# A change to a kernel

A Trainium2 kernel in raw Bass. Each change is traced through the code before it is run; then its result is given, and at the end why.

## The inputs

From the reference program:

~~~python
D_MODEL = 1024
BATCH = 1
SEQ = 512
DEPTH = 4
CTX_LEN = 256
GRID_W = 64
N_MIXERS = 3
EPS = 1e-6
GDN_HEAD_DIM = 128
GDN_QK_HEADS = D_MODEL // GDN_HEAD_DIM
GDN_V_HEADS = 2 * GDN_QK_HEADS
GDN_KEY_DIM = GDN_QK_HEADS * GDN_HEAD_DIM
GDN_VAL_DIM = GDN_V_HEADS * GDN_HEAD_DIM
GDN_CONV_DIM = 2 * GDN_KEY_DIM + GDN_VAL_DIM
GDN_IN_DIM = GDN_CONV_DIM + GDN_VAL_DIM + 4 * GDN_V_HEADS
GDN_CONV_WIDTH = 4
GDN_CHUNK = 64
LRU_WIDTH = D_MODEL
LRU_BLOCKS = 8
LRU_BLOCK = LRU_WIDTH // LRU_BLOCKS
LRU_CONV_WIDTH = 4
LRU_C = 8.0
ATT_HEAD_DIM = 64
ATT_Q_HEADS = D_MODEL // ATT_HEAD_DIM
ATT_KV_HEADS = ATT_Q_HEADS // 4
ATT_GROUP = ATT_Q_HEADS // ATT_KV_HEADS
ATT_Q_DIM = ATT_Q_HEADS * ATT_HEAD_DIM
ATT_KV_DIM = ATT_KV_HEADS * ATT_HEAD_DIM
ATT_IN_DIM = 2 * ATT_Q_DIM + 2 * ATT_KV_DIM
ATT_WINDOW = 128
ATT_BLOCK = 128
ROPE_BASE = 10000.0
N_GDN_LAYERS = (DEPTH + 2) // 3
N_LRU_LAYERS = (DEPTH + 1) // 3
N_ATT_LAYERS = DEPTH // 3
~~~

The reference program's inputs, by name, type and shape:

~~~text
x: float32 [1, 512, 1024]
c: float32 [1, 1024]
ctx: float32 [1, 256, 1024]
c_ctx: float32 [1024]
ada_w: float32 [4, 1024, 3072]
ada_b: float32 [4, 3072]
norm_pre: float32 [4, 1024]
norm_post: float32 [4, 1024]
gdn_w_in: float32 [2, 1024, 6208]
gdn_conv_w: float32 [2, 4, 4096]
gdn_a_log: float32 [2, 2, 16]
gdn_dt_bias: float32 [2, 2, 16]
gdn_g_norm: float32 [2, 128]
gdn_w_out: float32 [2, 2048, 1024]
lru_w_in: float32 [1, 1024, 2048]
lru_conv_w: float32 [1, 4, 1024]
lru_conv_b: float32 [1, 1024]
lru_w_ra: float32 [1, 2, 8, 128, 128]
lru_b_ra: float32 [1, 2, 1024]
lru_w_ri: float32 [1, 2, 8, 128, 128]
lru_b_ri: float32 [1, 2, 1024]
lru_lam: float32 [1, 2, 1024]
lru_w_out: float32 [1, 1024, 1024]
att_w_in: float32 [1, 1024, 2560]
att_sinks: float32 [1, 16]
att_w_out: float32 [1, 1024, 1024]
~~~

## The kernel

This version passes the check below. Parts that the changes do not touch are left out, as marked.

~~~python
from contextlib import ExitStack
import numpy as np
import concourse.bass as bass
from concourse import mybir
F32 = mybir.dt.float32
U32 = mybir.dt.uint32
BF16 = mybir.dt.bfloat16
ACT = mybir.ActivationFunctionType
ALU = mybir.AluOpType
AX = mybir.AxisListType
ds = bass.ds
D = 1024
P = 128
KD = D // P
SEQ, CTX = 512, 256
T = CTX + SEQ
NT = T // P
CT = CTX // P
DEPTH = 4
EPS = 1e-6
PARTS = ((0, CTX), (CTX, T))
# ... lines 22 to 24 left out
LRU_N = 8
AKV, AGRP, AHD, WIN = 4, 4, 64, 128
# ... lines 27 to 60 left out
class Sig:
    def __init__(self, env, name, per=1, step=1, loops=1):
        if name not in env.counted:
            sem = env.ctx.enter_context(env.nc.semaphore(name))
            env.counted[name] = [sem, per * step]
            env.raised.append((sem, per * step))
        entry = env.counted[name]
        self.sem, self.base = entry
        self.per, self.step, self.n = per, step, 0
        entry[1] += loops * per * step
    def at(self, h, k=None):
        k = self.per if k is None else k
        return h * (self.per * self.step) + (self.base + k * self.step)
    def next(self, h):
        self.n = self.n % self.per + 1
        return self.at(h, self.n)
def hold(env, eng):
    eng.sem_inc(env.held, 1)
# ... lines 79 to 86 left out
        env = Env()
        env.raised = []
        env.nc, env.ctx, env.a, env.counted = nc, ctx, a, {}
        sb = lambda n, s, d=F32: ctx.enter_context(nc.sbuf_tensor(n, s, d))
        env.cst = sb("cst", [P, CST_W])
        env.mask = sb("mask", [P, MASK_W], U32)
        env.vec = sb("vec", [P, 5, P])
        env.mod = sb("mod", [P, DEPTH, 24, 2])
        env.amul = sb("amul", [P, DEPTH, KD, 2])
        env.gmul = sb("gmul", [P, DEPTH, KD, 2])
        env.stat = sb("stat", [P, 8, 16])
        env.epsc = sb("epsc", [P, 4])
        env.identb = sb("identb", [P, P], BF16)
        env.x = sb("x", [P, NT, D])
        env.hT = sb("hT", [P, KD, T])
        env.W = sb("W", [P, 6, KD, P])
        arena_bytes = (nc.sbuf_bytes_remaining() if callable(nc.sbuf_bytes_remaining) else nc.sbuf_bytes_remaining) - 256
        arena_bytes = arena_bytes // 64 * 64
        env.arena_w = arena_bytes // 4
        env.arena = sb("arena", [P, env.arena_w])
        env.ps = ctx.enter_context(nc.psum_tensor("ps", [P, 8, 512], F32))
        env.ident, env.ones, env.upper, env.lower, env.cap_f, env.cap_b, env.perm = (
            env.cst[:, i * P:(i + 1) * P] for i in range(7))
        env.cos, env.sin = (env.cst[:, 7 * P + i * SEQ:7 * P + (i + 1) * SEQ] for i in range(2))
        env.band = env.cst[:, 7 * P + 2 * SEQ:]
        env.m4 = env.mask[:].rearrange("p (two l c) -> p two l c", two=2, l=LEVELS)
        env.held = ctx.enter_context(nc.semaphore("held"))
        env.bar = ctx.enter_context(nc.semaphore("phase_done"))
# ... lines 115 to 153 left out
def carve(env, specs):
    o, out = 0, {}
    for name, shape, *count in specs:
        n = int(np.prod(shape))
        views = []
        for _ in range(count[0] if count else 1):
            v = env.arena[:, o:o + n] if name[-1] != "b" else env.arena[:, o:o + n // 2].bitcast(BF16)
            if len(shape) == 2:
                v = v.rearrange("p (a b) -> p a b", a=shape[0])
            elif len(shape) == 3:
                v = v.rearrange("p (a b c) -> p a b c", a=shape[0], b=shape[1])
            views.append(v)
            o += ((n if name[-1] != "b" else n // 2) + 7) // 8 * 8
        out[name] = views if count else views[0]
    assert o <= env.arena_w, (o, env.arena_w)
    return Views(out)
def flat(ap):
    return ap.rearrange("p a b -> p (a b)")
C_ROW, CCTX_ROW, PRE_ROW, POST_ROW, CB_ROW, BRA_ROW, BRI_ROW = 0, 8, 16, 48, 80, 88, 104
ADAB_ROW, LAM_ROW, GN_ROW = 0, 96, 112
def start_phase(env):
    a = env.a
    v = carve(env, ADA_ARENA)
    env.ada_wsem = [Sig(env, f"ada_w{i}", 1, 16, DEPTH) for i in range(ADA_CHUNKS)]
# ... lines 178 to 187 left out
    def sync(sp):
# ... lines 189 to 193 left out
        for name, blk, row, n in loads:
            src = flat_dram(a[name]).rearrange("(r q) -> r q", q=P)
# ... lines 196 to 234 left out
def ada_load(env, sp, v, wsem, layer, c):
    src = env.a["ada_w"].rearrange("l (k p) n -> l p k n", p=P)
    sp.dma_start(v.w[:, c], src[layer, :, :, c * 512:(c + 1) * 512].rearrange("o p k n -> (o p) k n")).then_inc(wsem[c].sem, 16)
def ada_phase(env):
# ... lines 239 to 280 left out
    def vector(dve):
# ... lines 282 to 288 left out
        bias = env.vec[:, 1, ADAB_ROW:ADAB_ROW + 96].rearrange("p (l n) -> p l n", l=DEPTH)
# ... lines 290 to 306 left out
def norm_phase(env, l):
    v = carve(env, [("xn", (NT, D)), ("junk", (2, D))])
    sq = Sig(env, f"n{l}_sq", NT + 2)
# ... lines 310 to 314 left out
    def scalar(act):
# ... lines 316 to 321 left out
        for k in range(KD):
            act.wait_ge(tr.sem, tr.at(0, 2 * k + 2))
            act.activation(env.hT[:, k, CTX:T], env.ps[:, 2 * (k % 2) + 1, :], ACT.Identity,
                           bias=env.mod[:, l, k, 0:1], scale=env.amul[:, l, k, 0:1]).then_inc(ev_l.sem, 1)
# ... lines 326 to 352 left out
def project(pe, env, slot, banks):
    for b, (t0, t1) in zip(banks, PARTS):
        for k in range(KD):
            mm = pe.matmul(env.ps[:, b, 0:t1 - t0], env.W[:, slot, k, :], env.hT[:, k, t0:t1],
                           start=(k == 0), stop=(k == KD - 1))
    return mm
def ones_sum(pe, env, src, banks):
    for b, (t0, t1) in zip(banks, PARTS):
        mm = pe.matmul(env.ps[:, b, 0:t1 - t0], env.ones, src[:, t0:t1], start=True, stop=True)
    return mm
PADW = T + 6
PAD_AT = (2, 4 + CTX)
CONVW = T + 2
def conv(dve, acc, pad, w, sig, h):
# ... lines 367 to 372 left out
class Seq:
    def __init__(self, env, name, keys, step=1, inner=None):
        if name not in env.counted:
            sem = env.ctx.enter_context(env.nc.semaphore(name))
            env.counted[name] = [sem, step]
            env.raised.append((sem, step))
        entry = env.counted[name]
        self.name, self.keys = name, list(keys)
        self.sem, self.base, self.step, self.n = entry[0], entry[1], step, 0
        self.place = {key: i for i, key in enumerate(self.keys)}
        self.units = {key[0] for key in self.keys} if inner is None else set(inner)
        entry[1] += step * len(self.keys)
    def at(self, *key):
        if key not in self.place:
            assert key[0] not in self.units, (self.name, key)
            return self.base
        return self.base + self.step * (self.place[key] + 1)
    def up(self, *key):
        assert self.keys[self.n] == key, (self.name, self.keys[self.n], key)
        self.n += 1
        return self.sem, self.step
# ... lines 394 to 400 left out
    plan, done, uses, before, last_in = {}, {}, [], {}, {}
# ... lines 402 to 405 left out
        def add(use, b, lo=0, hi=None):
# ... lines 407 to 427 left out
        spent, goal, at = 0.0, 0.0, 0
# ... lines 429 to 440 left out
def gdn_phase(env, l, j):
# ... lines 442 to 444 left out
    w_in = a["gdn_w_in"][j]
    NEG, KDEC, DCH = range(3)
# ... lines 447 to 456 left out
    plan, done, uses, before = fill_plan(last)
    U = range(GU)
    SLOTS = range(-2, GU + 1)
    TILES = range(-2, 2 * GH - 2)
    BOTH = range(2)
    seq = lambda name, keys, step=1: Seq(env, "gdn_" + name, keys, step)
# ... lines 463 to 474 left out
    wz = seq("w_z", [(m,) for m in U], 16)
    el = seq("el", [(m, i) for m in U for i in range(6)], 16)
    eg = seq("eg", [(m, d) for m in U for d in BOTH], 16)
    st = seq("st", [(m,) for m in U], 16)
# ... lines 479 to 490 left out
    rev = seq("rev", [(m, i, d) for m in U for i in range(2) for d in BOTH])
# ... lines 492 to 514 left out
    og = seq("og", [(m, i) for m in U for i in range(2)])
# ... lines 516 to 547 left out
    def sync(sp):
# ... lines 549 to 555 left out
        def load_z(m):
            sp.dma_start(env.W[:, 2], wk[:, :, ZC + m * P:ZC + (m + 1) * P]).then_inc(*wz.up(m))
# ... lines 558 to 604 left out
    def tensor(pe):
        ps = env.ps
# ... lines 607 to 619 left out
        def fill(n, use, i, steps):
            m, part = n + 1, int(use[1])
            b, prev = before[n, use]
            t0, t1 = PARTS[part % 2]
# ... lines 624 to 636 left out
            elif use[0] in "XVZ":
                slot = "XVZ".index(use[0])
                if i == 0 and (part == 0 or q_from(n) and use[0] == "X" or last and use[0] == "Z"):
                    sig, key = ((wx, n), (wv, m), (wz, m))[slot]
# ... lines 641 to 728 left out
        def scan(m, p):
# ... lines 730 to 739 left out
                        pe.wait_ge(aev.sem, aev.at(m - 1, "t1"))
# ... lines 741 to 768 left out
    def scalar(act):
        ps = env.ps
# ... lines 771 to 775 left out
        act.activation(R1, R1, ACT.Exp, scale=-1.0).then_inc(*t_act.up("e1"))
        act.wait_ge(t_act.sem, t_act.at("e1"))
        act.activation(R1, R1, ACT.Ln, bias=env.epsc[:, 3:4]).then_inc(*t_act.up("l1"))
# ... lines 779 to 789 left out
        def keep(n, use):
            m, part = n + 1, int(use[1])
            b = before[n, use][0]
            t0, t1 = PARTS[part % 2]
            src = ps[:, b, 0:t1 - t0]
# ... lines 795 to 806 left out
                act.wait_ge(ad.sem, ad.at(n - 1, "t1"))
# ... lines 808 to 850 left out
        def values(m, s):
            for d in BOTH:
                c = chunk(d, s)
                act.wait_ge(rv.sem, rv.at(m, s, d))
                if s < NT - 1:
                    act.activation(v.VK[:, d], ps[:, 4 + d, P:2 * P], ACT.Copy,
                                   scale=sc_col(KDEC, c, m, d)).then_inc(*rve.up(m, s, d, "k"))
                if out_at(s):
                    act.copy(v.V[:, d], ps[:, 4 + d, P:2 * P]).then_inc(*rve.up(m, s, d, "v"))
        def silu_x(n):
# ... lines 861 to 868 left out
            for i, (t0, t1) in enumerate(PARTS):
                if t0 < q_from(n):
                    continue
                act.activation((v.k if n % 2 == 0 else v.q)[:, t0:t1], v.acc[:, 0, t0 + 2 * i:t1 + 2 * i],
                               ACT.Silu).then_inc(*sx.up(n, i))
        def silu_v(m):
            act.wait_ge(convv.sem, convv.at(m, 3))
            for i, (t0, t1) in enumerate(PARTS):
                act.activation(v.pad[:, 1, PAD_AT[i]:PAD_AT[i] + t1 - t0], v.acc[:, 1, t0 + 2 * i:t1 + 2 * i],
                               ACT.Silu).then_inc(*sv.up(m, i))
        for n in SLOTS:
            m = n + 1
            hold(env, act)
            act.preload_act_table_set(LNEXP)
            for p in range(POS):
# ... lines 884 to 889 left out
                if p == 11:
                    hold(env, act)
# ... lines 892 to 896 left out
    def vector(dve):
        ps = env.ps
# ... lines 899 to 911 left out
        dve.memset(v.pad, 0.0).then_inc(*t_set.up("pad"))
# ... lines 913 to 927 left out
        for i, (t0, t1) in enumerate(PARTS):
            dve.tensor_scalar(R0[:, t0:t1], ps[:, i, 0:t1 - t0], sgn, dtc, ALU.mult, ALU.add).then_inc(*t_dve.up(f"z{i}"))
# ... lines 930 to 935 left out
        dve.tensor_tensor(R0, R0, R1, ALU.add).then_inc(*t_dve.up("sp"))
        dve.wait_ge(t_dve.sem, t_dve.at("sp"))
# ... lines 938 to 969 left out
        convt = env.vec[:, 2 + j, :].rearrange("p (w t) -> p w t", w=4)
        def conv(i, tile, sig, key, lo):
            col = lambda w: convt[:, w, tile:tile + 1]
            acc, pad = v.acc[:, i], v.pad[:, i]
            lo = lo + 2 if lo else 0
            dve.tensor_scalar(acc[:, lo:CONVW], pad[:, lo:CONVW], col(0), None, ALU.mult).then_inc(*sig.up(key, 0))
            for w in range(1, 4):
                dve.wait_ge(sig.sem, sig.at(key, w - 1))
                dve.scalar_tensor_tensor(acc[:, lo:CONVW], pad[:, lo + w:w + CONVW], col(w), acc[:, lo:CONVW],
                                         ALU.mult, ALU.add).then_inc(*sig.up(key, w))
        def levels(m, p):
# ... lines 981 to 985 left out
            elif p < 15:
                lv = (p - 2) // 2
                s = 1 << lv
                for d in BOTH:
                    wide = lambda t: t.rearrange("p (b s) -> p b s", s=s).unsqueeze(1).broadcast_to([P, NT, 64 // s, s])
# ... lines 991 to 998 left out
                    hold(env, dve)
                    dve.copy_predicated(half_cols(Mb[d], s, d), wide(env.m4[:, d, lv]), src_m).then_inc(*inm.up(m, lv, d, "m"))
                    hold(env, dve)
# ... lines 1002 to 1019 left out
        def scan(m, p):
            s = p // 3
            for d in BOTH:
# ... lines 1023 to 1027 left out
                else:
                    dve.wait_ge(ro.sem, ro.at(m, s, d))
                    if s == 0:
                        dve.tensor_copy(v.S[:, d], ps[:, 4 + d, 2 * P:3 * P]).then_inc(*rue.up(m, s, d, "s"))
                    elif s < NT - 1:
                        dve.scalar_tensor_tensor(v.S[:, d], v.S[:, d], sc_col(DCH, c, m, d), ps[:, 4 + d, 2 * P:3 * P],
# ... lines 1034 to 1037 left out
                    if s == LO // P and d == 0:
                        dve.wait_ge(st.sem, st.at(m - 2))
# ... lines 1040 to 1043 left out
        def finish(m):
            ot = v.OT[:, m % 2, LO:T]
            dve.wait_ge(ors.sem, ors.at(m))
            dve.scalar_tensor_tensor(ot, ot, env.vec[:, 1, GN_ROW + j:GN_ROW + j + 1], v.sq[:, LO:T],
                                     ALU.mult, ALU.mult).then_inc(*og.up(m, 0))
            dve.wait_ge(og.sem, og.at(m, 0))
            dve.wait_ge(aev.sem, aev.at(m - 1, "Z1"))
            dve.tensor_tensor(ot, ot, v.sz[:, m % 2, LO:T], ALU.mult).then_inc(*og.up(m, 1))
        for n in SLOTS:
            m = n + 1
            for p in range(POS):
                if p == 0 and n % 2 and m in U:
                    dve.wait_ge(aev.sem, aev.at(n - 1, "G1"))
                    dve.tensor_tensor(v.KK, v.KK, v.offneg.unsqueeze(1).broadcast_to([P, NT, P]), ALU.mult).then_inc(*kkn.up(m // 2))
                if m in U and (p == 1 or p == 17 or (p >= 2 and p % 2 == 0 and p <= 16) or p == 19):
                    levels(m, p)
                if n in U and 2 <= p <= 17 and p % 3 != 1:
                    scan(n, p)
                if p == 7 and n in TILES:
# ... lines 1063 to 1065 left out
                    conv(0, h + (8 if n % 2 == 0 else 0), convx, n, q_from(n))
                if p == 9 and n - 1 in U:
                    finish(n - 1)
                if p == 13 and m in U:
                    dve.wait_ge(aev.sem, aev.at(n, "V1"))
                    dve.wait_ge(sv.sem, sv.at(m - 1, 1))
                    conv(1, 16 + m, convv, m, 0)
                if p == 15 and n in TILES:
# ... lines 1074 to 1076 left out
                    dve.tensor_tensor(t[:, lo:T], t[:, lo:T], v.sq[:, lo:T], ALU.mult).then_inc(*nrm.up(n))
    def gpsimd(pool):
        pool.wait_ge(t_set.sem, t_set.at("hot1"))
        pool.wait_ge(t_dve.sem, t_dve.at("neg"))
        idb = env.ident.unsqueeze(1).broadcast_to([P, NT, P])
        for n in SLOTS:
            m = n + 1
            if m in U:
                for d in BOTH:
                    pool.wait_ge(rf.sem, rf.at(m - 1, "c2", d))
                    pool.tensor_copy(Mb[d], idb).then_inc(*minit.up(m, d, "m"))
                    pool.tensor_copy(MTb[d], idb).then_inc(*minit.up(m, d, "t"))
                for d in BOTH:
                    pool.wait_ge(natb.sem, natb.at(m, d))
                    pool.tensor_tensor(v.NLOb[d], NAT[d], NATb[d], ALU.subtract).then_inc(*nlo.up(m, d))
                    pool.wait_ge(nlo.sem, nlo.at(m, d))
                    pool.tensor_tensor(NAT[d], NAT[d], idb, ALU.subtract).then_inc(*nati.up(m, d))
            if n in TILES:
                t = v.k if n % 2 == 0 else v.q
                pool.wait_ge(sx.sem, sx.at(n, 1))
                pool.wait_ge(og.sem, og.at(n - 1, 0))
                lo = q_from(n)
                pool.tensor_tensor(v.sq[:, lo:T], t[:, lo:T], t[:, lo:T], ALU.mult).then_inc(*sqx.up(n))
            if m in U:
                pool.wait_ge(nrm.sem, nrm.at(n if n % 2 else n - 1))
                pool.wait_ge(eg.sem, eg.at(m, 1))
                for d in BOTH:
                    qd = flat(QD[m % 2][d])[:, LO:T]
                    pool.tensor_tensor(qd, qd, v.q[:, LO:T], ALU.mult).then_inc(*qdd.up(m, d))
            if n % 2 and m in U:
                pool.wait_ge(rks.sem, rks.at(n, NT - 1, 1))
                pool.wait_ge(nrm.sem, nrm.at(n - 1))
                pool.tensor_copy(v.kS, v.k).then_inc(*ksd.up(m // 2))
            if n in U:
                pool.wait_ge(rue.sem, rue.at(n, NT - 1, 1, "o"))
                pool.wait_ge(nrm.sem, nrm.at(n))
                pool.wait_ge(og.sem, og.at(n - 1, 0))
                ot = v.OT[:, n % 2, LO:T]
                pool.tensor_tensor(v.sq[:, LO:T], ot, ot, ALU.mult).then_inc(*osq.up(n))
    return dict(sync=sync, tensor=tensor, scalar=scalar, vector=vector, gpsimd=gpsimd)
# ... lines 1117 to 1228 stand in the diff
        dve.wait_ge(lamd.sem, lamd.next(0))
        dve.wait_ge(lama.sem, lama.at(0))
        dve.tensor_scalar(v.lam[:, 2], v.lam[:, 1], 2.0, None, ALU.add).then_inc(lamd.sem, 1)
        dve.wait_ge(lamd.sem, lamd.next(0))
        dve.reciprocal(v.lam[:, 2], v.lam[:, 2]).then_inc(lamd.sem, 1)
        dve.wait_ge(lamd.sem, lamd.next(0))
        dve.tensor_tensor(v.lam[:, 3], v.lam[:, 1], v.lam[:, 2], ALU.mult).then_inc(lamd.sem, 1)
        dve.wait_ge(lamd.sem, lamd.next(0))
        dve.tensor_tensor(v.lam[:, 4], v.lam[:, 3], v.lam[:, 3], ALU.mult).then_inc(lamd.sem, 1)
        dve.wait_ge(lamd.sem, lamd.next(0))
        dve.tensor_scalar(v.lam[:, 5], v.lam[:, 4], 1.0 / 11, None, ALU.mult).then_inc(lamd.sem, 1)
        dve.wait_ge(lamd.sem, lamd.next(0))
        for c in (9, 7, 5, 3):
            dve.scalar_tensor_tensor(v.lam[:, 5], v.lam[:, 5], 1.0 / c, v.lam[:, 4], ALU.add, ALU.mult).then_inc(lamd.sem, 1)
            dve.wait_ge(lamd.sem, lamd.next(0))
        dve.scalar_tensor_tensor(v.lam[:, 5], v.lam[:, 5], 1.0, v.lam[:, 3], ALU.add, ALU.mult).then_inc(lamd.sem, 1)
# ... lines 1245 to 1315 stand in the diff
ATT_USES = ("KV0", "KV1", "Q00", "kd0", "Q01", "kd1", "kp", "vt", "Q10", "qp0", "Q11", "Z00", "qp1", "Z01", "Z10", "Z11")
ATT_THIRDS = (5, 3, 3)
def att_plan():
    plan, done = {}, {}
    for g in range(AKV):
        steps = [(use, i, c) for use in ATT_USES for i, c in enumerate(ATT_COST.get(use, ATT_COST.get(use[-1])))]
        last = {use: max(i for u, i, c in steps if u == use) for use in ATT_USES}
        each = sum(c for _, _, c in steps) / ATT_STEP
        spent, goal, at = 0.0, 0.0, 0
        for p in range(12 * (g - 1), 12 * g):
            for third in range(3):
                goal += each * ATT_THIRDS[third] / sum(ATT_THIRDS)
                here = []
                while at < len(steps) and (spent < goal - 1e-6 or (p == 12 * g - 1 and third == 2)):
                    use, i, c = steps[at]
                    here.append((g, use, i, i == last[use]))
                    spent += c
                    at += 1
                plan[p, third] = here
                done[p, third] = [(gg, use) for gg, use, i, end in here if end]
        assert at == len(steps)
    return plan, done
def att_phase(env, l):
    a = env.a
    j = 0
    SC = AHD ** -0.5
    v = carve(env, [("q", (2, T), 2), ("k", (T,), 2), ("sz", (2, T), 2), ("gt", (2, T), 2), ("vt", (NT, AHD), 2), ("kv", (T,)),
# ... lines 1343 to 1346 left out
    seq = lambda name, keys, step=1: Seq(env, "att_" + name, keys, step)
    G = range(AKV)
    TILES = range(AKV * NT)
    PAIRS = range(AKV * ATT_STEP)
    SLOTS = range(-ATT_STEP, AKV * ATT_STEP + 4)
    on_dve = ("kd1", "kp", "qp0", "qp1")
    before = {}
    for g in G:
        for i, use in enumerate(ATT_USES):
# ... lines 1356 to 1368 left out
    wz = seq("w_z", [(g, u) for g in G for u in range(2)], 16)
    st = seq("st", [(g,) for g in G], 16)
# ... lines 1371 to 1375 left out
    szd = seq("silu_z", [(g,) for g in G])
# ... lines 1377 to 1379 left out
    ex = seq("exp", [(p, i) for p in PAIRS for i in range(2)])
# ... lines 1381 to 1387 left out
    og = seq("gated", [(n,) for n in TILES])
# ... lines 1389 to 1401 left out
    def evict_source(use):
        b = fill_bank(use)
        return env.ps[:, b, 0:CTX] if use[-1] == "0" and use[0] in "KQZk" else env.ps[:, b, 0:SEQ]
    def lanes(use):
        return slice(0, CTX) if use[-1] == "0" else slice(CTX, T)
    def sync(sp):
        wk = a["att_w_in"][j].rearrange("(k p) n -> p k n", p=P)
        def load(g, kind):
            if kind == "KV":
                sp.dma_start(env.W[:, 0, :, 0:AHD], wk[:, :, KC + g * AHD:KC + (g + 1) * AHD]).then_inc(*wkv.up(g, 0))
                sp.dma_start(env.W[:, 0, :, AHD:P], wk[:, :, VC + g * AHD:VC + (g + 1) * AHD]).then_inc(*wkv.up(g, 1))
            for u in range(2):
                if kind == "Q":
                    c = QC + (2 * g + u) * P
                    sp.dma_start(env.W[:, 1 + u], wk[:, :, c:c + P]).then_inc(*wq.up(g, u))
                elif kind == "Z":
                    c = ZC + (2 * g + u) * P
                    sp.dma_start(env.W[:, 3 + u], wk[:, :, c:c + P]).then_inc(*wz.up(g, u))
        for kind in ("KV", "Q", "Z"):
            load(0, kind)
        sp.dma_start(v.sk, flat_dram(a["att_sinks"][j]).partition_broadcast(P)).then_inc(*skl.up("all"))
        for g in G:
            if g + 1 < AKV:
                for kind, use in (("KV", "KV1"), ("Q", "Q11"), ("Z", "Z11")):
                    sp.wait_ge(ad.sem, ad.at(g, use))
                    load(g + 1, kind)
            if g >= 1:
                sp.wait_ge(og.sem, og.at(NT * g - 1))
                sp.wait_ge(st.sem, st.at(g - 2))
                sp.dma_start(a["scratch"][2 * g - 2:2 * g].rearrange("u p t -> p u t"), v.gt[(g - 1) % 2]).then_inc(*st.up(g - 1))
        sp.wait_ge(og.sem, og.at(NT * AKV - 1))
        sp.wait_ge(st.sem, st.at(AKV - 2))
        sp.dma_start(a["scratch"][2 * AKV - 2:2 * AKV].rearrange("u p t -> p u t"), v.gt[(AKV - 1) % 2]).then_inc(*st.up(AKV - 1))
        sp.wait_ge(st.sem, st.at(AKV - 1))
    def tensor(pe):
        ps = env.ps
        pe.wait_ge(cst.sem, cst.at("pdup1"))
        def fill(g, use, i, end):
            b = fill_bank(use)
            if i == 0:
                prev = before[g, use]
                sig = dev if prev[1] in on_dve else aev
                pe.wait_ge(sig.sem, sig.at(*prev))
            if use[0] in "KQZ":
                slot = 0 if use[0] == "K" else (1 if use[0] == "Q" else 3) + int(use[1])
                if i == 0 and use[-1] == "0":
                    sig, key = {"K": (wkv, 1), "Q": (wq, 1), "Z": (wz, 1)}[use[0]]
                    pe.wait_ge(sig.sem, sig.at(g, key))
                t0, t1 = PARTS[int(use[-1])]
                mm = pe.matmul(ps[:, b, 0:t1 - t0], env.W[:, slot, i, :], env.hT[:, i, t0:t1], start=(i == 0), stop=(i == KD - 1))
            elif use == "vt":
                mm = pe.transpose(ps[:, b, i * AHD:(i + 1) * AHD], v.kv[AHD:P, i * P:(i + 1) * P], env.ident[AHD:P, AHD:P])
            elif use[0] == "k":
                pe.wait_ge(aev.sem, aev.at(g, "KV1"))
                src = v.kv[0:AHD, lanes(use)]
                mm = pe.matmul(ps[:, b, 0:CTX if use == "kd0" else SEQ], flat(v.pdup if use == "kp" else v.dup)[0:AHD], src,
                               start=True, stop=True)
            else:
                u = int(use[2])
                pe.wait_ge(aev.sem, aev.at(g, f"Q{u}1"))
                mm = pe.matmul(ps[:, b, 0:SEQ], env.perm, v.q[g % 2][:, u, CTX:T], start=True, stop=True)
            if end:
                mm.then_inc(*ad.up(g, use))
        def scores(p):
# ... lines 1466 to 1469 left out
            pe.wait_ge(ex.sem, ex.at(p - 1, 1))
            w = len(blocks(t)) * P
            segs = [(0, 0, CTX)]
            if window(t):
                lo, hi = window(t)
                segs.append((CTX, lo * P, (hi + 1 - lo) * P))
            edges = [(at, e) for at, e, there in ((CTX, 0, w > CTX and lo < t), (w - P, 1, w > CTX and hi > t)) if there]
# ... lines 1477 to 1501 left out
        def values(n):
# ... lines 1503 to 1505 left out
            pe.wait_ge(og.sem, og.at(n - 1))
            for i, kt in enumerate(bl):
# ... lines 1508 to 1521 left out
    def scalar(act):
        ps = env.ps
        def keep(g, use):
            act.wait_ge(ad.sem, ad.at(g, use))
            src = evict_source(use)
            if use[0] == "K":
                act.wait_ge(ad.sem, ad.at(g - 1, "vt"))
                act.copy(v.kv[:, lanes(use)], src).then_inc(*aev.up(g, use))
            elif use[0] == "Q":
                act.wait_ge(sc.sem, sc.at(ATT_STEP * (g - 1) - 1, 1))
                act.activation(v.q[g % 2][:, int(use[1]), lanes(use)], src, ACT.Copy, scale=SC).then_inc(*aev.up(g, use))
            elif use == "kd0":
                act.wait_ge(sc.sem, sc.at(ATT_STEP * (g - 1) - 1, 1))
                act.copy(v.k[g % 2][:, 0:CTX], src).then_inc(*aev.up(g, use))
            elif use == "vt":
                act.wait_ge(pv.sem, pv.at(NT * (g - 1) - 1))
                act.copy(v.vt[g % 2], ps[:, fill_bank(use), 0:NT * AHD].rearrange("p (t e) -> p t e", t=NT)).then_inc(*aev.up(g, use))
            else:
                act.wait_ge(og.sem, og.at(NT * (g - 1) - 1))
                act.copy(v.sz[g % 2][:, int(use[1]), lanes(use)], src).then_inc(*aev.up(g, use))
        def exps(p):
# ... lines 1543 to 1545 left out
            for i in range(2):
# ... lines 1547 to 1551 left out
                act.activation(v.s[n % 2][:, r, 0:w], pair_cols(w, i), ACT.Exp, bias=v.nm[:, n % 2, r:r + 1],
                               accum_out=v.sums[:, n % 2, r:r + 1]).then_inc(*ex.up(p, i))
            if pair == 1:
                act.wait_ge(sed.sem, sed.at(n))
                act.activation(v.es[:, n % 2], v.se[:, n % 2], ACT.Exp).then_inc(*esd.up(n))
        for p in SLOTS:
            if p in PAIRS:
                exps(p)
            for third in range(3):
# ... lines 1561 to 1563 left out
                for n, i in turns_at(p, third):
                    act.wait_ge(tp.sem, tp.at(n, i))
                    act.wait_ge(pv.sem, pv.at(n - 2))
                    act.copy(v.pt[n % 2][:, i], ps[:, 4, :]).then_inc(*te.up(n, i))
            if (p + 1) % ATT_STEP == 0 and (p + 1) // ATT_STEP < AKV:
                g = (p + 1) // ATT_STEP
                act.wait_ge(aev.sem, aev.at(g, "Z11"))
                act.activation(v.sz[g % 2], v.sz[g % 2], ACT.Silu).then_inc(*szd.up(g))
    def vector(dve):
        ps = env.ps
# ... lines 1574 to 1579 left out
        def rope(g, use):
            dve.wait_ge(ad.sem, ad.at(g, use))
            src = evict_source(use)
# ... lines 1583 to 1635 left out
    def gpsimd(pool):
        for g in G:
            k = v.k[g % 2][:, CTX:T]
            pool.wait_ge(dev.sem, dev.at(g, "kp"))
            pool.tensor_tensor(k, k, v.rot, ALU.add).then_inc(*rad.up(g, "k"))
            for u in range(2):
                q = v.q[g % 2][:, u, CTX:T]
                pool.wait_ge(ad.sem, ad.at(g, f"qp{u}"))
                pool.tensor_tensor(q, q, env.cos, ALU.mult).then_inc(*cosd.up(g, u))
                pool.wait_ge(dev.sem, dev.at(g, f"qp{u}"))
                pool.wait_ge(cosd.sem, cosd.at(g, u))
                pool.tensor_tensor(q, q, v.rot, ALU.add).then_inc(*rad.up(g, u))
    return dict(sync=sync, tensor=tensor, scalar=scalar, vector=vector, gpsimd=gpsimd)
def out_phase(env, l):
# ... lines 1650 to 1672 left out
            sp.dma_start(v.g[:, k, g0:T], a["scratch"][k][:, g0:T]).then_inc(ld[k // 4].sem, 16)
# ... lines 1674 to 1677 left out
        ps = env.ps
# ... lines 1679 to 1714 left out
    def vector(dve):
# ... lines 1716 to 1724 left out
        for n, t in enumerate(tiles):
            st = lambda r: env.stat[:, r, n:n + 1]
# ... lines 1727 to 1739 left out
    def gpsimd(pool):
        for n, t in enumerate(tiles):
            pool.wait_ge(std.sem, std.at(0, 5 * n + 5))
            pool.tensor_tensor(env.x[:, t], env.x[:, t], yt[:, n % 2], ALU.add).then_inc(xad.sem, 1)
            pool.wait_ge(xad.sem, xad.next(0))
# ... lines 1745 to 1754 left out
def kernel(**inputs):
# ... lines 1756 to 1760 left out
    for name in _INS:
        arrays[f"in_{name}"] = np.ascontiguousarray(inputs[name])
        aps[name] = nc.dram_tensor(f"in_{name}", arrays[f"in_{name}"].shape, F32, kind="ExternalInput").ap()
    for name, arr, dt in (("cst", cst, F32), ("mask", mask, U32)):
        arrays[f"in_{name}"] = arr
        aps[name] = nc.dram_tensor(f"in_{name}", arr.shape, dt, kind="ExternalInput").ap()
    aps["rows"] = nc.dram_tensor("decay_rows", (2, 16, T), F32).ap()
    aps["split"] = nc.dram_tensor("decay_split", (2, 16, 6, T), BF16).ap()
    aps["scratch"] = nc.dram_tensor("gated", (16, P, T), F32).ap()
    aps["out"] = nc.dram_tensor("out_0", (1, SEQ, D), F32, kind="ExternalOutput").ap()
    build(nc, aps)
    return _run(nc, [arrays], core_ids=[0]).results[0]["out_0"]
~~~

## The check

Each version is built for the chip and then run in the instruction-level simulator with its race detector on. The run must end, and the outputs must be finite and agree with the reference within bounds. A version can fail by a data race, a semaphore race, a deadlock, NaN or inf, wrong values, a read of memory that it has not written, or a refusal by the build. The simulator fills memory that was never written with NaN and refuses most reads of bytes that still belong to an earlier tile. The race detector takes semaphore waits and drains, with what follows from them, as order. Queue order serves between TensorE's matmuls and transposes, except in the row-tile case below; on another engine it does not order a compute instruction's write after an earlier compute instruction's read, whatever the distance. It also counts as data races, when nothing orders them, two engines on one PSUM bank and 32-partition quadrant, reads included; two matmuls from different row tiles of one tiling mode into one bank and quadrant; and two Pool instructions in which different Q7 cores both read or both write the same 16 partitions, the cores being counted from each operand's start partition. A wait on an engine's compute instruction covers its earlier compute instructions. Most reads of SBUF or PSUM bytes last written under another tensor's name are refused, padding included.

## Change 1, to the kernel above

~~~diff
--- before.py
+++ after.py
@@ -1117,112 +1117,126 @@
 def lru_phase(env, l):
     a = env.a
     j = 0
-    v = carve(env, [("pad", (PADW,)), ("acc", (CONVW,)), ("u", (T,)), ("sg", (T,)), ("cw", (12,)), ("lam", (6, 16)),
-                    ("gt", (T,)), ("h0", (T,)), ("h1", (T,)),
-                    ("r", (2, T)), ("i", (2, T)), ("sq", (2, T)), ("rc", (2, T)), ("a", (2, T)), ("gw", (4, P))])
-    S = lambda n, per=1, step=1: Sig(env, "lru_" + n, per, step, LRU_N)
-    w_ld = [S(f"w_ld{i}", (1, 1, 4)[i], 16) for i in range(3)]
-    lamd = Sig(env, "lru_lam_dve", 15)
+    v = carve(env, [("pad", (PADW,), 2), ("acc", (CONVW,), 2), ("sg", (T,), 2), ("gt", (T,), 2), ("lam", (7, 16)), ("h0", (T,)), ("h1", (T,)),
+                    ("r", (2, T), 2), ("i", (2, T), 2), ("t", (2, T), 2), ("a", (2, T), 2), ("gw", (4, P), 2)])
+    N = range(LRU_N)
+    seq = lambda name, keys, step=1: Seq(env, "lru_" + name, keys, step)
+    per = lambda *inner: [(n,) + k for n in N for k in inner]
+    one, two, four = [()], [(0,), (1,)], [(0,), (1,), (2,), (3,)]
+    lamd = Sig(env, "lru_lam_dve", 17)
     lama = Sig(env, "lru_lam_act", 1)
-    stage = S("stage", 3)
-    proj = S("proj", 2)
-    padw = S("padw", 2)
-    convd = S("convd", 4)
-    ucp = S("ucp", 2)
-    sgd = S("sgd", 2)
-    gates = S("gates", 4)
-    gact = S("gact", 10)
-    sqr = S("sqr", 2)
-    rcd = S("rcd", 6)
-    iu = S("iu", 2)
-    bd = S("bd", 4)
-    scn = S("scn", 3)
-    og = S("og", 2)
-    st = S("st", 1, 16)
+    wu = seq("w_u", per(*one), 16)
+    wz = seq("w_z", per(*one), 16)
+    wg = seq("w_g", per(*four), 16)
+    st = seq("st", per(*one), 16)
+    ud = seq("u_done", per(*one))
+    zd = seq("z_done", per(*one))
+    gd = seq("g_done", per(*four))
+    pad = seq("pad", per(*two))
+    sgd = seq("silu_z", per(*two))
+    sig = seq("sigmoid", per(*[(g, i) for g in range(4) for i in range(2)]))
+    th = seq("tanh", per(*two))
+    ex = seq("decay", per(*two))
+    sq = seq("root", per(*two))
+    cv = seq("conv", per(*four))
+    iu = seq("iu", per(*[(d, i) for d in range(2) for i in range(2)]))
+    bd = seq("b", per(*[(d, i) for d in range(2) for i in range(2)]))
+    scn = seq("scan", per((0,), (1,), (2,)))
+    og = seq("og", per(*two))
     U0 = D
-    w_in = a["lru_w_in"][j].rearrange("(k p) n -> p k n", p=P)
-    gw = [a[n][j].rearrange("d n c e -> n d c e") for n in ("lru_w_ra", "lru_w_ri")]
+    ACC_AT = (0, CTX + 2)
+    def u_part(n, i):
+        t0, t1 = PARTS[i]
+        return v.acc[n % 2][:, ACC_AT[i]:ACC_AT[i] + t1 - t0]
     def sync(sp):
-        def load(i, h):
-            if i < 2:
-                sp.dma_start(env.W[:, i], w_in[:, :, ds(h * P + (U0 if i == 0 else 0), P)]).then_inc(w_ld[i].sem, 16)
-            else:
-                for d in range(2):
-                    for g in range(2):
-                        sp.dma_start(v.gw[:, 2 * d + g], gw[g][ds(h, 1), d].rearrange("o c e -> (o c) e")).then_inc(w_ld[2].sem, 16)
-        def store(h):
-            sp.wait_ge(og.sem, og.at(h))
-            sp.dma_start(a["scratch"][ds(h, 1)].rearrange("o p t -> (o p) t"), v.gt).then_inc(st.sem, 16)
-        for i in range(3):
-            load(i, 0)
-        with sp.Fori(0, LRU_N - 1) as h:
-            for i, (sig, k) in enumerate(((proj, 1), (proj, 2), (gates, 4))):
-                sp.wait_ge(sig.sem, sig.at(h, k))
-                hold(env, sp)
-                load(i, h + 1)
-            store(h)
-        store(LRU_N - 1)
+        w_in = a["lru_w_in"][j].rearrange("(k p) n -> p k n", p=P)
+        gw = (a["lru_w_ra"][j], a["lru_w_ri"][j])
+        def load(n):
+            sp.dma_start(env.W[:, n % 2], w_in[:, :, U0 + n * P:U0 + (n + 1) * P]).then_inc(*wu.up(n))
+            sp.dma_start(env.W[:, 2 + n % 2], w_in[:, :, n * P:(n + 1) * P]).then_inc(*wz.up(n))
+            for g in range(4):
+                sp.dma_start(v.gw[n % 2][:, g], gw[g % 2][g // 2, n]).then_inc(*wg.up(n, g))
+        load(0)
+        for n in N:
+            if n + 1 < LRU_N:
+                sp.wait_ge(gd.sem, gd.at(n - 1, 3))
+                load(n + 1)
+            if n >= 1:
+                sp.wait_ge(og.sem, og.at(n - 1, 1))
+                sp.wait_ge(st.sem, st.at(n - 2))
+                sp.dma_start(a["scratch"][n - 1], v.gt[(n - 1) % 2]).then_inc(*st.up(n - 1))
+        sp.wait_ge(og.sem, og.at(LRU_N - 1, 1))
+        sp.wait_ge(st.sem, st.at(LRU_N - 2))
+        sp.dma_start(a["scratch"][LRU_N - 1], v.gt[(LRU_N - 1) % 2]).then_inc(*st.up(LRU_N - 1))
         sp.wait_ge(st.sem, st.at(LRU_N - 1))
     def tensor(pe):
-        pe.wait_ge(lamd.sem, lamd.at(0))
-        with pe.Fori(0, LRU_N) as h:
-            pe.wait_ge(w_ld[0].sem, w_ld[0].at(h))
-            pe.wait_ge(gact.sem, gact.at(h, 0))
-            project(pe, env, 0, (0, 1)).then_inc(proj.sem, 1)
-            pe.wait_ge(w_ld[1].sem, w_ld[1].at(h))
-            project(pe, env, 1, (2, 3)).then_inc(proj.sem, 1)
-            pe.wait_ge(w_ld[2].sem, w_ld[2].at(h))
-            pe.wait_ge(ucp.sem, ucp.at(h))
-            pe.wait_ge(padw.sem, padw.at(h))
+        ps = env.ps
+        def project_u(n):
+            pe.wait_ge(wu.sem, wu.at(n))
+            pe.wait_ge(pad.sem, pad.at(n - 1, 1))
+            project(pe, env, n % 2, (0, 1)).then_inc(*ud.up(n))
+        project_u(0)
+        for n in N:
+            pe.wait_ge(wz.sem, wz.at(n))
+            pe.wait_ge(sgd.sem, sgd.at(n - 1, 1))
+            project(pe, env, 2 + n % 2, (2, 3)).then_inc(*zd.up(n))
+            pe.wait_ge(wg.sem, wg.at(n, 3))
+            pe.wait_ge(cv.sem, cv.at(n, 3))
             for g in range(4):
-                if g == 3:
-                    pe.wait_ge(sgd.sem, sgd.at(h))
-                for b, (t0, t1) in enumerate(PARTS):
-                    mm = pe.matmul(env.ps[:, (4, 6, 0, 2)[g] + b, 0:t1 - t0], v.gw[:, g], v.u[:, t0:t1], start=True, stop=True)
-                mm.then_inc(gates.sem, 1)
+                if g >= 2:
+                    pe.wait_ge(sig.sem, sig.at(n, g - 2, 1))
+                else:
+                    pe.wait_ge(sig.sem, sig.at(n - 1, g + 2, 1))
+                for i in range(2):
+                    mm = pe.matmul(ps[:, 4 + 2 * (g % 2) + i, 0:PARTS[i][1] - PARTS[i][0]], v.gw[n % 2][:, g], u_part(n, i),
+                                   start=True, stop=True)
+                mm.then_inc(*gd.up(n, g))
+            if n + 1 < LRU_N:
+                project_u(n + 1)
     def scalar(act):
         ps = env.ps
-        act.wait_ge(lamd.sem, lamd.at(0, 3))
+        act.wait_ge(lamd.sem, lamd.at(0, 4))
         hold(env, act)
         act.preload_act_table_set(LNEXP)
         act.activation(v.lam[:, 1], v.lam[:, 1], ACT.Exp, scale=-1.0).then_inc(lama.sem, 1)
         act.wait_ge(lama.sem, lama.next(0))
-        with act.Fori(0, LRU_N) as h:
-            act.wait_ge(proj.sem, proj.at(h, 1))
-            act.wait_ge(convd.sem, convd.at(h, 0))
+        def keep_u(n):
+            act.wait_ge(ud.sem, ud.at(n))
+            act.wait_ge(cv.sem, cv.at(n - 2, 3))
             for i, (t0, t1) in enumerate(PARTS):
-                act.copy(v.pad[:, PAD_AT[i]:PAD_AT[i] + t1 - t0], ps[:, i, 0:t1 - t0]).then_inc(padw.sem, 1)
-                act.wait_ge(padw.sem, padw.next(h))
-            act.wait_ge(og.sem, og.at(h, 0))
-            act.wait_ge(proj.sem, proj.at(h, 2))
+                act.copy(v.pad[n % 2][:, PAD_AT[i]:PAD_AT[i] + t1 - t0], ps[:, i, 0:t1 - t0]).then_inc(*pad.up(n, i))
+        keep_u(0)
+        act.wait_ge(lamd.sem, lamd.at(0))
+        for n in N:
+            act.wait_ge(zd.sem, zd.at(n))
+            act.wait_ge(og.sem, og.at(n - 2, 1))
             for i, (t0, t1) in enumerate(PARTS):
-                act.activation(v.sg[:, t0:t1], ps[:, 2 + i, 0:t1 - t0], ACT.Silu).then_inc(sgd.sem, 1)
-                act.wait_ge(sgd.sem, sgd.next(h))
-            act.wait_ge(convd.sem, convd.at(h))
-            act.wait_ge(iu.sem, iu.at(h, 0))
-            act.wait_ge(gates.sem, gates.at(h, 0))
-            for i, (t0, t1) in enumerate(PARTS):
-                act.copy(v.u[:, t0:t1], v.acc[:, t0 + 2 * i:t1 + 2 * i]).then_inc(ucp.sem, 1)
-                act.wait_ge(ucp.sem, ucp.next(h))
-            act.wait_ge(stage.sem, stage.at(h))
-            act.wait_ge(rcd.sem, rcd.at(h, 0))
-            act.wait_ge(bd.sem, bd.at(h, 0))
+                act.activation(v.sg[n % 2][:, t0:t1], ps[:, 2 + i, 0:t1 - t0], ACT.Silu).then_inc(*sgd.up(n, i))
+            for g in range(4):
+                act.wait_ge(gd.sem, gd.at(n, g))
+                if g == 0:
+                    act.wait_ge(bd.sem, bd.at(n - 2, 1, 1))
+                col = (BRA_ROW, BRI_ROW)[g % 2] + 8 * (g // 2) + n
+                for i, (t0, t1) in enumerate(PARTS):
+                    act.activation((v.r, v.i)[g % 2][n % 2][:, g // 2, t0:t1], ps[:, 4 + 2 * (g % 2) + i, 0:t1 - t0], ACT.Sigmoid,
+                                   bias=env.vec[:, 0, col:col + 1]).then_inc(*sig.up(n, g, i))
+            act.wait_ge(sig.sem, sig.at(n, 3, 1))
+            act.wait_ge(scn.sem, scn.at(n - 2, 2))
             for d in range(2):
-                for g in range(2):
-                    act.wait_ge(gates.sem, gates.at(h, 2 * d + g + 1))
-                    for i, (t0, t1) in enumerate(PARTS):
-                        act.activation((v.r, v.i)[g][:, d, t0:t1], ps[:, (4, 6, 0, 2)[2 * d + g] + i, 0:t1 - t0],
-                                       ACT.Sigmoid, bias=v.cw[:, 5 + 2 * d + g:6 + 2 * d + g]).then_inc(gact.sem, 1)
-                        act.wait_ge(gact.sem, gact.next(h))
-                act.activation(v.r[:, d], v.r[:, d], ACT.Tanh, scale=v.cw[:, 9 + d:10 + d]).then_inc(gact.sem, 1)
-                act.wait_ge(gact.sem, gact.next(h))
+                act.activation(v.t[n % 2][:, d], v.r[n % 2][:, d], ACT.Tanh, scale=v.lam[:, 5, 8 * d + n:8 * d + n + 1]).then_inc(*th.up(n, d))
             for d in range(2):
-                act.activation(v.sq[:, d], v.r[:, d], ACT.Sqrt, scale=-4.0).then_inc(sqr.sem, 1)
-                act.wait_ge(sqr.sem, sqr.next(h))
+                act.activation(v.a[n % 2][:, d], v.r[n % 2][:, d], ACT.Exp, scale=v.lam[:, 6, 8 * d + n:8 * d + n + 1]).then_inc(*ex.up(n, d))
+            act.wait_ge(th.sem, th.at(n, 1))
+            for d in range(2):
+                act.activation(v.t[n % 2][:, d], v.t[n % 2][:, d], ACT.Sqrt, scale=-1.0).then_inc(*sq.up(n, d))
+            if n + 1 < LRU_N:
+                keep_u(n + 1)
     def vector(dve):
         lam = env.vec[:, 1, LAM_ROW:LAM_ROW + 16]
-        dve.memset(v.pad, 0.0).then_inc(lamd.sem, 1)
-        dve.wait_ge(lamd.sem, lamd.next(0))
+        for i in range(2):
+            dve.memset(v.pad[i], 0.0).then_inc(lamd.sem, 1)
+            lamd.next(0)
+        dve.wait_ge(lamd.sem, lamd.at(0, 2))
         dve.tensor_scalar(v.lam[:, 0], lam, -1.0, 0.0, ALU.mult, ALU.max).then_inc(lamd.sem, 1)
         dve.wait_ge(lamd.sem, lamd.next(0))
         dve.scalar_tensor_tensor(v.lam[:, 1], lam, -1.0, lam, ALU.mult, ALU.max).then_inc(lamd.sem, 1)
@@ -1245,71 +1259,57 @@
         dve.wait_ge(lamd.sem, lamd.next(0))
         dve.scalar_tensor_tensor(v.lam[:, 5], v.lam[:, 5], 2.0, v.lam[:, 0], ALU.mult, ALU.add).then_inc(lamd.sem, 1)
         dve.wait_ge(lamd.sem, lamd.next(0))
+        dve.tensor_scalar(v.lam[:, 6], v.lam[:, 5], -8.0, None, ALU.mult).then_inc(lamd.sem, 1)
+        dve.wait_ge(lamd.sem, lamd.next(0))
         dve.tensor_scalar(v.lam[:, 5], v.lam[:, 5], -4.0, None, ALU.mult).then_inc(lamd.sem, 1)
         dve.wait_ge(lamd.sem, lamd.next(0))
-        with dve.Fori(0, LRU_N) as h:
-            dve.wait_ge(padw.sem, padw.at(h))
-            dve.wait_ge(stage.sem, stage.at(h))
-            dve.wait_ge(ucp.sem, ucp.at(h, 0))
-            dve.tensor_scalar(v.acc, v.pad[:, 0:CONVW], v.cw[:, 0:1], v.cw[:, 4:5], ALU.mult, ALU.add).then_inc(convd.sem, 1)
-            dve.wait_ge(convd.sem, convd.next(h))
-            for w_ in range(1, 4):
-                dve.scalar_tensor_tensor(v.acc, v.pad[:, w_:w_ + CONVW], v.cw[:, w_:w_ + 1], v.acc,
-                                         ALU.mult, ALU.add).then_inc(convd.sem, 1)
-                dve.wait_ge(convd.sem, convd.next(h))
+        convt = env.vec[:, 4, 0:32].rearrange("p (w t) -> p w t", w=4)
+        def conv_u(n):
+            acc, src = v.acc[n % 2][:, 0:CONVW], v.pad[n % 2]
+            dve.wait_ge(pad.sem, pad.at(n, 1))
+            dve.wait_ge(gd.sem, gd.at(n - 2, 3))
+            dve.wait_ge(iu.sem, iu.at(n - 2, 1, 1))
+            dve.tensor_scalar(acc, src[:, 0:CONVW], convt[:, 0, n:n + 1], env.vec[:, 0, CB_ROW + n:CB_ROW + n + 1],
+                              ALU.mult, ALU.add).then_inc(*cv.up(n, 0))
+            for w in range(1, 4):
+                dve.wait_ge(cv.sem, cv.at(n, w - 1))
+                dve.scalar_tensor_tensor(acc, src[:, w:w + CONVW], convt[:, w, n:n + 1], acc,
+                                         ALU.mult, ALU.add).then_inc(*cv.up(n, w))
+        def recur(n):
+            A, B = v.a[n % 2], v.t[n % 2]
             for d in range(2):
-                dve.wait_ge(gact.sem, gact.at(h, 5 * d + 5))
-                dve.tensor_scalar(v.rc[:, d], v.r[:, d], -1.0, 1.0, ALU.mult, ALU.add).then_inc(rcd.sem, 1)
-                dve.wait_ge(rcd.sem, rcd.next(h))
-                dve.reciprocal(v.rc[:, d], v.rc[:, d]).then_inc(rcd.sem, 1)
-                dve.wait_ge(rcd.sem, rcd.next(h))
-                dve.tensor_scalar(v.a[:, d], v.rc[:, d], 2.0, -1.0, ALU.mult, ALU.add).then_inc(rcd.sem, 1)
-                dve.wait_ge(rcd.sem, rcd.next(h))
+                dve.wait_ge(ex.sem, ex.at(n, d))
+                dve.wait_ge(sq.sem, sq.at(n, d))
+                dve.scalar_tensor_tensor(B[:, d], A[:, d], 1.0, B[:, d], ALU.add, ALU.mult).then_inc(*bd.up(n, d, 0))
+                dve.wait_ge(bd.sem, bd.at(n, d, 0))
+                dve.wait_ge(iu.sem, iu.at(n, d, 1))
+                dve.tensor_tensor(B[:, d], B[:, d], v.i[n % 2][:, d], ALU.mult).then_inc(*bd.up(n, d, 1))
+            dve.wait_ge(bd.sem, bd.at(n, 1, 1))
+            dve.tensor_tensor_scan(v.h0, A[:, 0], B[:, 0], 0.0, ALU.mult, ALU.add).then_inc(*scn.up(n, 0))
+            rev = lambda x, t0, t1: x[:, t0:t1][:, ::-1]
+            dve.tensor_tensor_scan(rev(v.h1, 0, CTX), rev(A[:, 1], 0, CTX), rev(B[:, 1], 0, CTX), 0.0,
+                                   ALU.mult, ALU.add).then_inc(*scn.up(n, 1))
+            dve.wait_ge(scn.sem, scn.at(n, 1))
+            dve.tensor_tensor_scan(rev(v.h1, CTX, T), rev(A[:, 1], CTX, T), rev(B[:, 1], CTX, T),
+                                   v.h1[:, 0:1], ALU.mult, ALU.add).then_inc(*scn.up(n, 2))
+            dve.wait_ge(scn.sem, scn.at(n, 2))
+            dve.wait_ge(st.sem, st.at(n - 2))
+            dve.tensor_tensor(v.gt[n % 2], v.h0, v.h1, ALU.add).then_inc(*og.up(n, 0))
+            dve.wait_ge(og.sem, og.at(n, 0))
+            dve.wait_ge(sgd.sem, sgd.at(n, 1))
+            dve.tensor_tensor(v.gt[n % 2], v.gt[n % 2], v.sg[n % 2], ALU.mult).then_inc(*og.up(n, 1))
+        conv_u(0)
+        for n in N:
+            if n + 1 < LRU_N:
+                conv_u(n + 1)
+            recur(n)
+    def gpsimd(pool):
+        for n in N:
             for d in range(2):
-                dve.wait_ge(sqr.sem, sqr.at(h, d + 1))
-                dve.tensor_tensor(v.rc[:, d], v.rc[:, d], v.sq[:, d], ALU.mult).then_inc(bd.sem, 1)
-                dve.wait_ge(bd.sem, bd.next(h))
-                dve.wait_ge(iu.sem, iu.at(h, d + 1))
-                dve.tensor_tensor(v.rc[:, d], v.rc[:, d], v.i[:, d], ALU.mult).then_inc(bd.sem, 1)
-                dve.wait_ge(bd.sem, bd.next(h))
-            dve.tensor_tensor_scan(v.h0, v.a[:, 0], v.rc[:, 0], 0.0, ALU.mult, ALU.add).then_inc(scn.sem, 1)
-            dve.wait_ge(scn.sem, scn.next(h))
-            rev = lambda x, t0, t1: x[:, t0:t1][:, ::-1]
-            dve.tensor_tensor_scan(rev(v.h1, 0, CTX), rev(v.a[:, 1], 0, CTX), rev(v.rc[:, 1], 0, CTX), 0.0,
-                                   ALU.mult, ALU.add).then_inc(scn.sem, 1)
-            dve.wait_ge(scn.sem, scn.next(h))
-            dve.tensor_tensor_scan(rev(v.h1, CTX, T), rev(v.a[:, 1], CTX, T), rev(v.rc[:, 1], CTX, T),
-                                   v.h1[:, 0:1], ALU.mult, ALU.add).then_inc(scn.sem, 1)
-            dve.wait_ge(scn.sem, scn.next(h))
-            dve.tensor_tensor(v.h0, v.h0, v.h1, ALU.add).then_inc(og.sem, 1)
-            dve.wait_ge(og.sem, og.next(h))
-            dve.wait_ge(st.sem, st.at(h, 0))
-            dve.wait_ge(sgd.sem, sgd.at(h))
-            dve.tensor_tensor(v.gt, v.h0, v.sg, ALU.mult).then_inc(og.sem, 1)
-            dve.wait_ge(og.sem, og.next(h))
-    def gpsimd(pool):
-        pool.wait_ge(lamd.sem, lamd.at(0))
-        convt = env.vec[:, 4, 0:32].rearrange("p (w t) -> p w t", w=4)
-        with pool.Fori(0, LRU_N) as h:
-            pool.wait_ge(convd.sem, convd.at(h, 0))
-            pool.wait_ge(gact.sem, gact.at(h, 0))
-            hold(env, pool)
-            pool.tensor_copy(v.cw[:, 0:4].unsqueeze(2), convt[:, :, ds(h, 1)]).then_inc(stage.sem, 1)
-            pool.wait_ge(stage.sem, stage.next(h))
-            hold(env, pool)
-            pool.tensor_copy(v.cw[:, 4:5], env.vec[:, 0, CB_ROW:CB_ROW + 8][:, ds(h, 1)]).then_inc(stage.sem, 1)
-            pool.wait_ge(stage.sem, stage.next(h))
-            bias = env.vec[:, 0, BRA_ROW:BRA_ROW + 32].rearrange("p (g d n) -> p d g n", g=2, d=2)
-            hold(env, pool)
-            pool.tensor_copy(v.cw[:, 5:9].rearrange("p (d g) -> p d g", d=2).unsqueeze(3), bias[:, :, :, ds(h, 1)])
-            hold(env, pool)
-            pool.tensor_copy(v.cw[:, 9:11].unsqueeze(2), v.lam[:, 5].rearrange("p (d n) -> p d n", d=2)[:, :, ds(h, 1)]).then_inc(stage.sem, 1)
-            pool.wait_ge(stage.sem, stage.next(h))
-            for d in range(2):
-                pool.wait_ge(gact.sem, gact.at(h, 5 * d + 5))
-                pool.wait_ge(ucp.sem, ucp.at(h))
-                pool.tensor_tensor(v.i[:, d], v.i[:, d], v.u, ALU.mult).then_inc(iu.sem, 1)
-                pool.wait_ge(iu.sem, iu.next(h))
+                pool.wait_ge(sig.sem, sig.at(n, 2 * d + 1, 1))
+                for i, (t0, t1) in enumerate(PARTS):
+                    x = v.i[n % 2][:, d, t0:t1]
+                    pool.tensor_tensor(x, x, u_part(n, i), ALU.mult).then_inc(*iu.up(n, d, i))
     return dict(sync=sync, tensor=tensor, scalar=scalar, vector=vector, gpsimd=gpsimd)
 ATT_STEP = 2 * NT
 ATT_COST = {"0": (1,) * 8, "1": (2,) * 8, "kd0": (1,), "kd1": (2,), "kp": (2,), "vt": (0.26,) * 6, "qp0": (2,), "qp1": (2,)}
~~~

### Trace

1. Hunks in order.
 - `carve`: `pad`, `acc`, `sg`, `gt`, `r`, `i`, `a`, `gw` get two copies and `t` is new with two. `u`, `cw`, `sq`, `rc` go. `lam` grows to (7, 16).
 - Semaphores: the `Sig` set becomes `Seq` objects with one key per head. `lamd` goes from 15 to 17.
 - `sync`: the Fori is unrolled. `load(n)` fills `env.W[:, n % 2]`, `env.W[:, 2 + n % 2]` and `v.gw[n % 2]`, and stores come from `v.gt[(n - 1) % 2]`.
 - `tensor`: u in banks 0 and 1, z in 2 and 3, gates in 4 to 7, reading `acc` directly.
 - `scalar`: Silu, Sigmoid, Tanh, Exp, Sqrt, and `keep_u`.
 - `vector`: two memsets, a row `lam[:, 6]`, `conv_u`, `recur`.
 - `gpsimd`: staging removed, only the product of `i` and u stays.

2. Space. Rounded to 8 floats: pad 1552, acc 1552, sg 1536, gt 1536, lam 112, h0 and h1 1536, r/i/t/a 12288, gw 1024. The sum is 21136 floats, or 84544 bytes. The fixed buffers with printed sizes (`x`, `hT`, `W`, `vec` and small ones) take about 78 KB, and the widths of `cst` and `mask` are left out. Of about 208 KiB usable some 50 KB would remain for those two, so no tight sum appears. No name ends in "b", so all views stay F32.

3. The count of `lamd`. Two memsets, rows 0 and 1 (4 so far), row 2, the reciprocal, rows 3, 4 and 5 (9), four loop steps (13), two more steps (15), then `lam[:, 6]` (16) and the -4 scale (17). `lamd.next(0)` is called twice with its value dropped, so the next call after row 0 gives 3. ScalarE waits on `lamd.at(0, 4)`, which is row 1. The constant 17 agrees.

4. Arithmetic. The old a was (1+th)/(1-th), which is exp of twice the tanh argument. `lam[:, 6]` is -8 times the sum, taken before `lam[:, 5]` is scaled by -4, so a matches. The old b factor was sqrt(-4 th)/(1-th). The new one is sqrt(-th)·(1+a), and 1+a = 2/(1-th), so they are equal. The bias column for g=3, n=0 is 104+8, matching the (g d n) layout. `ACC_AT` = (0, 258) equals `t0 + 2 * i`.

5. PSUM banks. `project_u(n)` waits on `pad.at(n - 1, 1)`, after the copies out of banks 0 and 1. z waits on `sgd.at(n - 1, 1)`. Gates g=0 and 1 wait on `sig.at(n - 1, g + 2, 1)`, gates 2 and 3 on `sig.at(n, g - 2, 1)`. Each pair of banks has been read before it is rewritten.

6. SBUF reuse on ScalarE. Is the write of `v.r[n % 2]` ordered after Exp of n-2 on the same engine? `act.wait_ge(bd.sem, bd.at(n - 2, 1, 1))` follows DVE's waits on `ex` and `sq` of n-2, so it is. `t` and `a` are behind `scn.at(n - 2, 2)`, `sg` behind `og.at(n - 2, 1)`, `pad` behind `cv.at(n - 2, 3)`. In-place Sqrt has `th.at(n, 1)`.

7. SBUF reuse on DVE and Pool. `conv_u(n)` overwrites `acc[n % 2]` after `gd.at(n - 2, 3)` and `iu.at(n - 2, 1, 1)`. `h0` is rewritten at n after DVE waited on `og.at(n - 1, 0)`, the sum that read it. `gt` is behind `st.at(n - 2)`. Pool reads `acc` after `sig.at(n, 2 * d + 1, 1)`, which follows `gd`, which follows `cv.at(n, 3)`. All ordered.

8. Deadlock. DVE runs `conv_u(1)` before `recur(0)`. It needs `pad(1)`, from `keep_u(1)` at the end of ScalarE's head 0, which needs `ud(1)`, which PE gives after the gates of head 0. Those need `cv(0, 3)`, the loads of head 0 and sigmoids of head 0 only. In the middle, head 4 waits on ScalarE reach back to `recur(2)`. At n=7 there is neither `load(8)` nor `conv_u(8)`. No cycle appears.

9. Load semaphores. Every head's u weights count on one semaphore: `wu = seq("w_u", per(*one), 16)`. `wz` and `wg` are shared likewise. What lies between one head's load and the next? `sync` runs `load(0)`, then at n=0 waits `gd.at(-1, 3)`. Key -1 is not in `units`, so `Seq.at` returns `self.base`, a value already there. `load(1)` is issued with nothing waiting for `load(0)`.

10. Values, with base b. PE waits on `wu.at(0)` = b+16. The DMA into `W[:, 0]` adds 16 in parts, and the DMA into `W[:, 1]` adds another 16 in parts on the same semaphore. Eight from each make b+16 while half the engines of the first have not landed. The DMA page of the Trainium skill states exactly this: with two DMAs in flight on one semaphore a wait can pass early, and DMAs through one engine or queue are not ordered. So issue order on SP closes nothing. `wz.at(0)` = b+16 has the same defect. `wg.at(0, 3)` = b+64 can be met by parts of the eight gate DMAs.

11. Does it recur in the middle? `load(3)` waits on `gd.at(1, 3)`. Before that point PE waited on `wu.at(1)`, `wz.at(1)` and `wg.at(1, 3)`, but on nothing of `load(2)`: `project_u(2)` comes after the gates of head 1. So `load(2)` may still be in flight when `load(3)` goes out. The double buffer makes the memory slots disjoint, yet not the counts. At n=6, the last trip that loads, `load(7)` is issued after `gd(5, 3)` with `load(6)` possibly open.

12. Contrast with the stores. `sp.wait_ge(st.sem, st.at(n - 2))` stands before the store of n-1, so at most one store is open per semaphore. Step 9's loads have no such wait. The old loop loaded head h+1 only after `proj` or `gates` of h, which followed the waits on the loads of h.

13. Weighing. Waits on `wu`, `wz` and `wg` can each be met by increments of different DMAs, starting at the first head and on every build, since no order exists between `load(0)` and `load(1)`. The weight reads behind them would also be unordered in consequence, but the ambiguous wait is the root. Values in a timed run would probably come out right, and no other data race, deadlock or refusal was found. The forecast is a semaphore race on the weight-load semaphores.

Verdict before the run: it fails with a semaphore race (chance of passing: 6 in 100).

### Result

The version failed with a semaphore race.

~~~text
SemaphoreRace: PE (I-11548) waits for semaphore $192 lru_w_u >= 32, which can be met by SP (I-510) (incremented it to 32) and also by SP (I-517) (incremented it to 48): on hardware the wait may pass after either.
~~~

## Trying a fix

Steps 9 to 11 found this fault: `lru_w_u >= 32` is `wu.at(0)` with base 16, I-510 belongs to `load(0)` and I-517 to `load(1)`. The repair orders each load after its predecessor's full counts, on `wz` and `wg` too, without new semaphores.

~~~diff
--- before.py
+++ after.py
@@ -1161,4 +1161,7 @@
             if n + 1 < LRU_N:
                 sp.wait_ge(gd.sem, gd.at(n - 1, 3))
+                sp.wait_ge(wu.sem, wu.at(n))
+                sp.wait_ge(wz.sem, wz.at(n))
+                sp.wait_ge(wg.sem, wg.at(n, 3))
                 load(n + 1)
             if n >= 1:
~~~

Every increment of `load(n + 1)` now comes after the ones counted by `wu.at(n)`, `wz.at(n)` and `wg.at(n, 3)`, so the waits on PE have one meaning. The new waits depend only on loads already issued, hence no cycle; counts and space stay as they were. The double buffers still let head n + 1 load before head n is computed. The remaining risk is a second fault that this message hid, or one in left-out lines. Chance of passing: 88 in 100.

The patched version passed the check.

The run confirms that waiting on `wu.at(n)`, `wz.at(n)` and `wg.at(n, 3)` before `load(n + 1)` cures the fault; the patched version was not run on a chip. It gives up having the loads of two heads in flight together, but head n + 1 can still load before head n is computed. The three waits were run only as one hunk, so none of them is proven alone.

## Why change 1 failed

The rule that decides the case comes from the DMA page of the Trainium skill: two DMAs in flight on one semaphore can fill each other's count. Before the change, `sync` waited on `proj` or `gates` of head h, which PE raised only after its waits on `w_ld`, so the earlier load had landed. A chip would be exposed too: parts of both DMAs can meet the count while `env.W[:, 0]` is partly stale.

The trace in hindsight. Step 9 decided it, and step 10 gave the arithmetic that the message bears out. Step 1's "one key per head" is wrong: only `wu`, `wz`, `st`, `ud` and `zd` have one, the other `Seq` objects have two to eight (`wg` and `gd` four), and `lamd` and `lama` stay `Sig`. The forecast does not rest on that clause. Step 3's count of 17, step 2's 21136 floats (84544 bytes) and step 11's middle trip recount correctly. The defects named on `w_z` and `w_g` have the same form; the message reports `lru_w_u`, and the patched version orders all three. That pass also supports steps 4 to 8 in the simulator, since the patch leaves the code of the four other engines alone and only makes `sync` wait for earlier loads. Step 2's judgement that the space suffices leaned on the unprinted widths of `cst` and `mask`; the failing version got past the build, so space was enough.

To carry over. When loads are double-buffered but share one counting semaphore, check for each wait that every later DMA it does not count is issued after that wait, or after the DMAs it counts have reached their full count. DMAs that one wait counts together, as the four of a head on `wg`, may be in flight together. Run the first trip, where a wait on head n - 1 is already met at the base. Separate memory slots do not separate the counts.
